# A change to a kernel

A Trainium2 kernel in raw Bass. Each change is traced through the code before it is run; then its result is given, and at the end why.

## The inputs

From the reference program:

~~~python
D_MODEL = 1024
BATCH = 1
SEQ = 512
DEPTH = 2
CHUNK = 64
Q_BLOCK = 128
DSA_Q_BLOCK = 64
ROPE_THETA = 10000.0
HEAD_DIM = 64
LN_EPS = 1e-5
DIFF_HEADS = 4
DIFF_V_DIM = 2 * HEAD_DIM
DSA_HEADS = 8
IDX_HEADS = 4
DSA_TOPK_MAX = 256
IDX_W_SCALE = (IDX_HEADS * HEAD_DIM) ** -0.5
FOX_HEADS = 8
N_BRANCH = 3
BRANCH_WIDTH = 512
N_EXPERTS = 32
N_GROUPS = 4
EXPERTS_PER_GROUP = N_EXPERTS // N_GROUPS
TOP_K = 2
D_EXPERT = 512
MOE_BLOCK = 128
DEEPNORM_ALPHA = (2 * DEPTH) ** 0.25
DEEPNORM_BETA = (8 * DEPTH) ** -0.25
DIFF_QK_WIDTH = DIFF_HEADS * 2 * HEAD_DIM
DIFF_V_WIDTH = DIFF_HEADS * DIFF_V_DIM
DSA_WIDTH = DSA_HEADS * HEAD_DIM
IDX_Q_WIDTH = IDX_HEADS * HEAD_DIM
FOX_WIDTH = FOX_HEADS * HEAD_DIM
IN_SPLITS = (DIFF_QK_WIDTH, DIFF_QK_WIDTH, DIFF_V_WIDTH,
             DSA_WIDTH, DSA_WIDTH, DSA_WIDTH,
             IDX_Q_WIDTH, HEAD_DIM, IDX_HEADS,
             FOX_WIDTH, FOX_WIDTH, FOX_WIDTH, FOX_HEADS,
             N_BRANCH * D_MODEL)
def setup_inputs(seed: int = 0) -> dict:
    key = jax.random.key(seed)
    ks = jax.random.split(key, 20)
    def nrm(k, shape, scale):
        return jax.random.normal(k, shape, jnp.float32) * scale
    x = nrm(ks[0], (BATCH, SEQ, D_MODEL), 1.0)
    offset = jax.random.randint(ks[1], (BATCH, 1), 0, SEQ, dtype=jnp.int32)
    positions = offset + jnp.arange(SEQ, dtype=jnp.int32)[None, :]
    return {
        'x': x,
        'positions': positions,
        'ln_in_g': 1.0 + nrm(ks[2], (D_MODEL,), 0.02),
        'ln_in_b': nrm(ks[3], (D_MODEL,), 0.02),
        'w_in': nrm(ks[4], (DEPTH, D_MODEL, IN_WIDTH), D_MODEL ** -0.5),
        'b_forget': 3.0 + nrm(ks[5], (DEPTH, FOX_HEADS), 0.5),
        'diff_lam': nrm(ks[6], (DEPTH, 4, HEAD_DIM), 0.1),
        'diff_norm_g': 1.0 + nrm(ks[7], (DEPTH, DIFF_V_DIM), 0.02),
        'w_br': nrm(ks[8], (DEPTH, N_BRANCH, BRANCH_WIDTH, D_MODEL),
                    BRANCH_WIDTH ** -0.5 * DEEPNORM_BETA),
        'w_o': nrm(ks[9], (DEPTH, D_MODEL, D_MODEL), D_MODEL ** -0.5 * DEEPNORM_BETA),
        'ln1_g': 1.0 + nrm(ks[10], (DEPTH, D_MODEL), 0.02),
        'ln1_b': nrm(ks[11], (DEPTH, D_MODEL), 0.02),
        'w_router': nrm(ks[12], (D_MODEL, N_EXPERTS), D_MODEL ** -0.5),
        'b_router': nrm(ks[13], (N_EXPERTS,), 0.01),
        'w_gate': nrm(ks[14], (DEPTH, N_EXPERTS, D_MODEL, D_EXPERT), D_MODEL ** -0.5),
        'w_up': nrm(ks[15], (DEPTH, N_EXPERTS, D_MODEL, D_EXPERT), D_MODEL ** -0.5),
        'w_down': nrm(ks[16], (DEPTH, N_EXPERTS, D_EXPERT, D_MODEL),
                      D_EXPERT ** -0.5 * DEEPNORM_BETA),
        'ln2_g': 1.0 + nrm(ks[17], (DEPTH, D_MODEL), 0.02),
        'ln2_b': nrm(ks[18], (DEPTH, D_MODEL), 0.02),
    }
def setup_inputs(seed=0):
    import zlib
    import numpy as np
    out = dict(_drawn_inputs(seed))
    spreads = {}
    factors = {'diff_norm_g': 3.552}
    for name, (base, spread) in spreads.items():
        noise = np.random.default_rng([zlib.crc32(name.encode()), seed]).standard_normal(out[name].shape)
        drawn = base * np.exp(spread * noise) if base else spread * noise
        out[name] = __import__('jax').numpy.asarray(drawn.astype(out[name].dtype))
    for name, factor in factors.items():
        out[name] = (out[name] * factor).astype(out[name].dtype)
    return out
~~~

## The kernel

This version passes the check below. Parts that the changes do not touch are left out, as marked.

~~~python
import math
from contextlib import ExitStack
import numpy as np
import concourse.bass as bass
from concourse import mybir
ALU = mybir.AluOpType
ACT = mybir.ActivationFunctionType
AX = mybir.AxisListType
F32 = mybir.dt.float32
BF16 = mybir.dt.bfloat16
I32 = mybir.dt.int32
F32R = mybir.dt.float32r
# ... lines 13 to 15 left out
NT = T // P
D = 1024
KD = D // P
# ... lines 19 to 34 left out
BW = 512
KB = BW // P
# ... lines 37 to 40 left out
BRANCHES = ("f", "d", "s")
WBR = dict(d=0, s=1, f=2)
PAIRS = 4
NSTEP = PAIRS * NT
NDUO = NSTEP // 2
Q_ORDER = (0, 3, 1, 2)
BR_AT = (3, 4, 5, 6)
# ... lines 48 to 52 left out
NTURN = NEXP // EPT
# ... lines 54 to 70 left out
UNIT = PIECE // 4
# ... lines 72 to 76 left out
    def __init__(self, book, name, sem, turns=NTURN):
        self.book, self.sem, self.turns = book, sem, turns
# ... lines 79 to 81 left out
        book.live[name] = self.n
    def tick(self, key=None, by=1):
        s = self.book.scope
        self.n[s] += by
        if key is not None:
            self.marks[key] = (s, self.n[s])
        return by
# ... lines 89 to 102 left out
    def at(self, key, l=0, i=NTURN - 1):
        s, n = self.marks.get(key, ("pre", 0))
        return self.value(s, n, l, i)
    def start(self, l=0, i=0):
        return self.value(self.book.scope if self.book.scope == "pair" else "layer", 0, l, i)
# ... lines 108 to 111 left out
        self.totals, self.marks, self.live, self.where, self.scope = {}, {}, {}, {}, "pre"
# ... lines 113 to 119 left out
        self.full = Signal(book, f"bank{b}", full)
        self.read = read
def trunk(nc, book, ins, out):
# ... lines 123 to 128 left out
    with ExitStack() as ctx:
# ... lines 130 to 134 left out
        bank = [Bank(book, b, ps[:, b, :], ctx.enter_context(nc.semaphore(f"bank{b}_full")),
                     ctx.enter_context(nc.semaphore(f"bank{b}_read"))) for b in range(8)]
# ... lines 137 to 151 left out
        ident = cf[:, 0:P]
# ... lines 153 to 164 left out
        br = sb("br", [P, NEXP])
# ... lines 166 to 173 left out
        rstd = sb("rstd", [P, NT])
        with nc.sbuf_tensor("scr_r", [P, 18176], F32R) as scr_r:
            pass
        scr = sb("scr", [P, 18176])
# ... lines 178 to 206 left out
        cos, sin = scr[:, 17152:17664], scr[:, 17664:18176]
        onorm = [ptb[:, n, 512:512 + P] for n in range(2)]
        ln_at = dict(ln0=ring[:, MRING, :], ln1=scr[:, 14336:16384], ln2=ring[:, MRING, :])
        ln_params = {key: (at[:, 0:D], at[:, D:2 * D]) for key, at in ln_at.items()}
# ... lines 211 to 289 left out
        h_ready = signal("h_ready")
# ... lines 291 to 307 left out
        y_ready = signal("y_ready")
# ... lines 309 to 312 left out
        wo_ready = signal("wo_ready")
# ... lines 314 to 357 left out
        units = [(name, q) for name in pieces if name[1:] != "br" and name[:2] != "wo" and name != "fv"
# ... lines 359 to 399 left out
        def wait_unit_used(eng, name, q, l):
# ... lines 401 to 403 left out
            else:
                b = book.where.get(key, 0)
                eng.wait_ge(bank[b].full.sem, bank[b].full.at(key, l))
# ... lines 407 to 411 left out
        piece_no = {p_: n for n, p_ in enumerate(PIECES)}
# ... lines 413 to 418 left out
        def heads_of(part, br, n):
            head = part[:, n // NT, :]
            if br == "d":
                return head[:, tok(tile_of(n))]
# ... lines 423 to 429 stand in the diff
            return (4, 6, 0, 2)[t] + half
        def h_bank(key, t, half):
            return 2 * (t % 2) + half if key == "ln1" else c_bank(t, half)
        def width(t):
# ... lines 434 to 438 left out
        def tok(t):
            return slice(t * P, (t + 1) * P)
        def two(q):
            return slice(2 * q * P, 2 * (q + 1) * P)
        def half_rows(q):
            return slice(64 * q, 64 * q + 64)
        with nc.Block() as block:
# ... lines 446 to 456 left out
            def alone(eng):
                eng.sem_inc(idle, 1)
# ... lines 459 to 475 left out
            def _(sp):
# ... lines 477 to 509 left out
                with sp.Fori(0, DEPTH) as l:
                    book.scope = "layer"
                    one = bass.ds(l, 1)
                    def multiplied(key, i=NTURN - 1):
                        b = book.where.get(key, 0)
                        sp.wait_ge(bank[b].full.sem, bank[b].full.at(key, l, i))
                        alone(sp)
                    def released(name):
                        if name in last_reader:
                            multiplied(last_reader[name])
                        elif name == "fv":
                            b = c_bank(NT - 1, 0)
                            sp.wait_ge(bank[b].full.sem, bank[b].full.start(l))
# ... lines 523 to 526 left out
                    for n, name in enumerate(pieces):
# ... lines 528 to 530 left out
                        if n == MRING:
                            sp.wait_ge(h_ready.sem, h_ready.start(l))
# ... lines 533 to 586 left out
                    def gate_up_quarters(e, landed):
# ... lines 588 to 590 left out
                        for q in range(4):
                            cut = slice(q * UNIT, (q + 1) * UNIT)
# ... lines 593 to 620 left out
                    for q in range(4):
                        cut = slice(q * UNIT, (q + 1) * UNIT)
                        sp.dma_start(down_s[:, cut], w_down[one, last].rearrange("o q p c -> p (o q c)")[:, cut]).then_inc(
# ... lines 624 to 651 left out
                for t in range(NT):
                    sp.wait_ge(h_ready.sem, h_ready.at(("ln2", t), DEPTH - 1))
# ... lines 654 to 658 left out
            def _(pe):
                mm = nc.tensor.matmul
                turn = {"pj": 0}
                def free(b, l=0, i=0):
                    pe.wait_ge(bank[b].read, bank[b].full.now(l, i))
                def filled(ins, b, key):
                    book.where[key] = b
                    ins.then_inc(bank[b].full.sem, bank[b].full.tick(key))
# ... lines 667 to 674 stand in the diff
                            kd = 4 * half + k
                            ins = nc.tensor.transpose(bank[b].t[:, k * P:(k + 1) * P],
                                                      h[:, t, kd * P:(kd + 1) * P], ident)
                        filled(ins, b, (key, t, half))
                def split_product(out, a, b, first, last):
                    mm(out, a[0], b[1], start=first, stop=False)
                    mm(out, a[1], b[0], start=False, stop=False)
                    return mm(out, a[0], b[0], start=False, stop=last)
                def unit(name, q, l):
                    pe.wait_ge(lo_ready.sem, lo_ready.start(l) - 1 + q if unit_no[name, q] < 2 else lo_ready.at((name, q), l))
                    parts = [unit_part(part, name, q) for part in (w_hi, w_lo)]
                    return lambda k, c=slice(None): [part[:, k, c] for part in parts]
                def hT(k, c=slice(None)):
                    return hT_hi[:, k, c], hT_lo[:, k, c]
                def values_ahead(key, t, l=0, turn_in=None):
# ... lines 690 to 692 left out
                    for k in range(KD):
# ... lines 694 to 697 left out
                        cut = slice(k % 2 * BW, (k % 2 + 1) * BW)
                        ins = split_product(bank[b].t, hT(k, tok(t)), (fv_hi(k // 2)[:, cut], fv_lo(k // 2)[:, cut]),
                                            k == 0, k == KD - 1)
                    filled(ins, b, ("fv", key, t))
                def project(key, l, name, q, b=None):
                    if b is None:
                        b = turn["pj"] % 4
                        turn["pj"] += 1
                    w = unit(name, q, l)
                    free(b, l)
                    for k in range(KD):
                        ins = split_product(bank[b].t, w(k), hT(k), k == 0, k == KD - 1)
                    filled(ins, b, key)
# ... lines 711 to 717 stand in the diff
                    turn["pj"] += 1
                    free(b, l)
                    for k in range(KD):
                        ins = split_product(bank[b].t[0:KEY_W, :], w(k), hT(k), k == 0, k == KD - 1)
                    filled(ins, b, "ik")
                    for q, key in ((1, "iq0"), (2, "iq1")):
                        project(key, l, "idx", q)
                    project(("fq", 0), l, "fq", 0, 4)
# ... lines 726 to 743 left out
                def queries_keys_values(br, l):
# ... lines 745 to 750 left out
                    first = turn["pj"]
                    turn["pj"] += NT
                    for q in range(4):
                        w = unit(name, q, l)
                        for t in range(NT):
                            b = (first + t) % 4 if t < 2 else (5, 7)[t % 2]
                            if q == 0:
                                free(b, l)
# ... lines 759 to 764 left out
                def attention(br, l):
                    if br == "f":
                        pe.wait_ge(cum_ready.sem, cum_ready.at("cum", l))
                    else:
# ... lines 769 to 780 stand in the diff
                                free(2 * (n % 2) + j, l)
                        for n in duo:
                            p, t = n // NT, tile_of(n)
                            for j in range(2):
                                rows = slice(HD * j, HD * j + HD)
                                mm(bank[2 * (n % 2) + j].t[:, 0:width(t)], qT[rows, p, tok(t)],
# ... lines 787 to 825 left out
                    def values(n):
                        p, t = n // NT, tile_of(n)
                        b = o_bank(br, n)
                        cut = slice(n % 2 * P, (n % 2 + 1) * P)
# ... lines 830 to 855 left out
                    def between(m, part):
                        if m < NDUO:
                            gate_half(2 * m + part)
                        else:
                            for c in (2 * part, 2 * part + 1):
                                widen(br, c, range(KB - 1), l)
                    for m in range(NDUO + 1):
                        now, before, normed = ((2 * m - k, 2 * m - k + 1) for k in (0, 2, 4))
                        if m < NDUO:
                            scores(now)
                        for part in range(2):
                            if m >= 1:
                                turn_probs(before[part])
                            if part and br == "d" and m >= 2:
# ... lines 870 to 886 stand in the diff
                    cut = slice(c * P, (c + 1) * P)
                    for k in parts:
                        b = br_bank(br, c)
                        if k == 0:
                            free(b, l)
                        if c == 0 and k == 0:
                            pe.wait_ge(wbr_ready.sem, wbr_ready.at((br, KB - 1), l))
                            for n in ((NSTEP - NT - 2, NSTEP - NT - 1) if br == "d" else (NSTEP - NT - 1,)):
                                heads_rounded(br, n, l)
                        if c == 0 and k == KB - 1:
                            for n in ((NSTEP - 2, NSTEP - 1) if br == "d" else (NSTEP - 1,)):
                                heads_rounded(br, n, l)
                        ins = split_product(bank[b].t, (wbr_hi(k)[:, cut], wbr_lo(br, k)[:, cut]),
                                            (oT_hi[:, k, :], oT_lo[:, k, :]), k == 0, k == KB - 1)
                    if KB - 1 in parts:
                        filled(ins, b, ("br", br, c))
                def gated_output(br, l):
                    for c in range(4):
                        widen(br, c, (KB - 1,), l)
                    for c in range(4, KD):
                        widen(br, c, range(KB) if br_bank(br, c) < 4 else (KB - 1,), l)
                def output(l):
# ... lines 909 to 926 stand in the diff
                    free(4, l)
                    for t in range(NT - 1):
                        if t:
                            turned(t, l)
                        for k in range(KD):
                            q = NEXP * (k % 4)
# ... lines 933 to 938 stand in the diff
                    alone(pe)
                    for t in range(NT - 1):
                        ins = mm(bank[6].t[:, t * NEXP:(t + 1) * NEXP], aff_parts[:, tok(t)], quarters,
                                 start=True, stop=True)
                    filled(ins, 6, "aff")
                    transpose_tile("ln1", NT - 1, l)
                def one_tile(k, t):
                    return hT_one[t][k // 4][:, tok(k % 4)]
# ... lines 947 to 953 stand in the diff
                        ins = mm(bank[7].t[:, 0:NEXP], one_tile(k, NT - 1), wr[:, k * NEXP:(k + 1) * NEXP],
                                 start=(k == 0), stop=(k == KD - 1))
                    filled(ins, 7, "router")
                    pe.wait_ge(hot_ready.sem, hot_ready.at("hot", l))
                    free(5, l)
                    for t in range(NT + 1):
                        for u in range(min(t + 1, NT)):
                            ins = mm(bank[5].t[:, t * NEXP:(t + 1) * NEXP], tri if u == t else ones, both[:, u, :],
# ... lines 962 to 964 left out
                    free(4, l)
# ... lines 966 to 1018 left out
                def expert_turn(l, i):
                    def piece_landed(e, m):
                        s, n = expert_slot(e, m), piece_no[e, m]
                        pe.wait_ge(land[s].sem, land[s].at(("first", SLOT_ORDER.index(s)), l) + 16 * CUTS_AFTER_FIRST[n])
# ... lines 1023 to 1100 left out
                for b in range(4, 8):
                    pe.sem_inc(bank[b].full.sem, bank[b].full.tick())
                    pe.sem_inc(bank[b].read, 1)
                pe.sem_inc(over_y.sem, over_y.tick())
                count_blocks(pe)
                with pe.Fori(0, DEPTH) as l:
# ... lines 1107 to 1119 left out
                    for b in range(8):
                        pe.wait_ge(bank[b].read, bank[b].full.now(l))
# ... lines 1122 to 1135 left out
            def _(act):
                rope_n = [0]
                split = [0]
                def filled(b, key, l=0, i=NTURN - 1):
                    act.wait_ge(bank[b].full.sem, bank[b].full.at(key, l, i))
                def in_sbuf(b, key, l=0, i=NTURN - 1):
                    act.wait_ge(bank[b].read, bank[b].full.at(key, l, i))
                def copy(dst, b, src, scale=1.0):
                    nc.scalar.activation(dst, src, ACT.Copy, scale=scale).then_inc(bank[b].read, 1)
# ... lines 1145 to 1152 left out
                def split_to(last, l):
                    while split[0] <= unit_no[last]:
                        name, q = units[split[0]]
                        s = in_slot[name]
                        act.wait_ge(land[s].sem, land[s].start(l) if name == "idx" else land[s].at(name, l))
                        if split[0] >= 2:
                            wait_unit_used(act, *units[split[0] - 2], l)
                        nc.scalar.activation(unit_part(w_hi, name, q), raw_unit(name, q), ACT.Copy).then_inc(
                            hi_ready.sem, hi_ready.tick((name, q)))
                        split[0] += 1
# ... lines 1163 to 1179 left out
                def take_z(key, l, scale=1.0, after=None):
# ... lines 1181 to 1191 left out
                    ins.then_inc(bank[b].read, 1)
# ... lines 1193 to 1204 left out
                def plain(key, dst, l, sc):
                    b = book.where.get(key, 0)
# ... lines 1207 to 1212 left out
                    nc.scalar.activation(ffe, ffe, ACT.Exp).then_inc(act_seq.sem, act_seq.tick("ffe"))
                def logarithm(l):
                    act.wait_ge(act_seq.sem, act_seq.at("ffe", l))
# ... lines 1216 to 1221 stand in the diff
                    for what in "qk":
                        for n in range(KB):
                            key = (br + what, n)
                            if key != ("fk", KB - 1):
                                split_to(units[unit_no[key] + 2], l)
                            sc = SCALE if what == "q" else 1.0
                            if br == "f":
                                if key != ("fq", 0):
                                    plain(key, (qT if what == "q" else kT)[:, n, :], l, sc)
                                split_to(units[unit_no[key] + 2], l)
# ... lines 1232 to 1245 left out
                    act.wait_ge(land[s].sem, land[s].at(br + "br", l))
# ... lines 1247 to 1251 left out
                def attention(br, l):
                    first = unit_no[br + "g0", 0]
                    def exps(n):
# ... lines 1255 to 1259 left out
                        for j in range(2):
                            b = 2 * (n % 2) + j
                            nc.scalar.activation(pbuf[:, n % 2, j, 0:W], bank[b].t[:, 0:W], ACT.Exp,
                                                 bias=neg_max[n % 2][:, j:j + 1],
                                                 accum_out=psum_row[n % 2][:, j:j + 1]).then_inc(bank[b].read, 1)
# ... lines 1265 to 1350 left out
                with act.Fori(0, DEPTH) as l:
                    book.scope = "layer"
                    rope_n[0] = 0
                    act.wait_ge(h_ready.sem, h_ready.start(l))
# ... lines 1355 to 1362 left out
                    for t in range(1, NT):
                        for hd in range(IDX_H):
# ... lines 1365 to 1367 left out
                            nc.scalar.activation(relu[m % 2][:, 0:width(t)], bank[hd].t[:, 0:width(t)],
                                                 ACT.Relu).then_inc(bank[hd].read, 1)
# ... lines 1370 to 1374 left out
                    for t in range(NT):
# ... lines 1376 to 1379 left out
                        if t == NT - 2:
# ... lines 1381 to 1384 left out
                            nc.scalar.activation(aff[:, 0:NT - 1, :], bank[6].t[:, 0:(NT - 1) * NEXP].rearrange(
                                "p (t e) -> p t e", e=NEXP), ACT.Sigmoid).then_inc(bank[6].read, 1)
# ... lines 1387 to 1429 left out
            def _(dve):
# ... lines 1431 to 1435 left out
                def filled(b, key, l=0, i=NTURN - 1):
                    dve.wait_ge(bank[b].full.sem, bank[b].full.at(key, l, i))
                def in_sbuf(b, key, l=0, i=NTURN - 1):
                    dve.wait_ge(bank[b].read, bank[b].full.at(key, l, i))
                def split_to(last, l):
                    while split[0] <= unit_no[last]:
                        name, q = units[split[0]]
                        dve.wait_ge(hi_ready.sem, hi_ready.at((name, q), l))
                        V.tensor_tensor(unit_part(w_lo, name, q), raw_unit(name, q),
                                        unit_part(w_hi, name, q).bitcast(F32), ALU.subtract).then_inc(
                            lo_ready.sem, lo_ready.tick((name, q)))
                        split[0] += 1
                def take_hT(key, t, l):
                    for half in range(2):
# ... lines 1450 to 1452 left out
                        V.tensor_tensor(hT_lo[:, dst[0], dst[1]], bank[b].t.rearrange("p (k c) -> p k c", c=P),
                                        hT_hi[:, dst[0], dst[1]].bitcast(F32), ALU.subtract).then_inc(bank[b].read, 1)
                    dve.wait_ge(bank[b].read, bank[b].full.at((key, t, 1), l))
                    dve.wait_ge(bank[b - 1].read, bank[b - 1].full.at((key, t, 0), l))
# ... lines 1457 to 1473 left out
                def moments_done(key, t, l):
# ... lines 1475 to 1479 left out
                    V.tensor_scalar(lameps[:, t:t + 1], moments[:, t, 1:2], EPS, None, ALU.add).then_inc(
                        moments_ready.sem, moments_ready.tick((key, t)))
                def normalise(key, t, l):
                    if t == 0:
                        landed = dict(ln0=ln0_land, ln1=ln_land, ln2=ln2_land)[key]
                        dve.wait_ge(landed.sem, landed.at(key, l))
                    if key == "ln2":
                        for half in range(2):
                            b, cut = c_bank(t, half), slice(half * 512, (half + 1) * 512)
                            V.scalar_tensor_tensor(h[:, t, cut], bank[b].t, moments[:, t, 0:1], ln_params[key][0][:, cut],
                                                   ALU.subtract, ALU.mult).then_inc(bank[b].read, 1)
                        for half in range(2):
                            in_sbuf(c_bank(t, half), ("c", t, half), l)
                    else:
# ... lines 1494 to 1501 stand in the diff
                        half_stats(t, 0)
                    for t in range(NT):
                        mixer_half(t, 1, l)
                        half_stats(t, 1)
                        moments_done("ln1", t, l)
                        normalise("ln1", t, l)
# ... lines 1508 to 1541 left out
                def rope(r, key, src_key, dst, l):
                    zb = book.where.get(src_key, 0)
                    dve.wait_ge(z_ready.sem, z_ready.at(r, l))
                    V.tensor_tensor(r1, z[r % 2], cos, ALU.mult).then_inc(dve_seq.sem, dve_seq.tick())
# ... lines 1546 to 1550 left out
                    V.tensor_tensor(dst, r1, r2, ALU.add).then_inc(roped.sem, roped.tick(("n", r)))
# ... lines 1552 to 1602 left out
                def attention(br, l):
                    first = unit_no[br + "g0", 0]
# ... lines 1605 to 1611 left out
                    def normalise(n):
# ... lines 1613 to 1619 left out
                        if br == "d":
                            link(V.tensor_tensor(rcl[n % 2], r[:, 1:2], neg_lam, ALU.mult), l)
                            link(V.tensor_scalar(pb[1], pb[1], rcl[n % 2], None, ALU.mult), l)
                            V.scalar_tensor_tensor(pb[0], pb[0], r[:, 0:1], pb[1], ALU.mult, ALU.add).then_inc(
# ... lines 1624 to 1628 left out
                    def take_probs(n):
# ... lines 1630 to 1633 left out
                        V.tensor_copy(ptb[:, n % 2, 512:512 + W], bank[5].t[:, 0:W]).then_inc(bank[5].read, 1)
                    def head_norm(n):
# ... lines 1636 to 1638 left out
                        V.scalar_tensor_tensor(onorm[n % 2], bank[b].t[:, 0:P], rms[n % 2], norm_g[:, :], ALU.mult,
                                               ALU.mult).then_inc(bank[b].read, 1)
                    def low_heads(m):
                        b = o_bank(br, m)
                        dve.wait_ge(o_rounded.sem, o_rounded.at((br, m), l))
                        V.tensor_tensor(heads_of(oT_lo, br, m), o_cols(br, m, b), heads_of(oT_hi, br, m).bitcast(F32),
                                        ALU.subtract).then_inc(bank[b].read, 1)
                    def low_branch_weight(k):
                        dve.wait_ge(wbr_rounded.sem, wbr_rounded.at((br, k), l))
                        V.tensor_tensor(wbr_lo(br, k), wbr_raw(br, k), wbr_hi(k).bitcast(F32), ALU.subtract).then_inc(
                            wbr_ready.sem, wbr_ready.tick((br, k)))
                    for m in range(NDUO + 2):
                        now, before, done = ((2 * m - k, 2 * m - k + 1) for k in (0, 2, 4))
                        for part in range(2):
# ... lines 1653 to 1656 left out
                            if part == 0 and br == "s" and m == NDUO:
# ... lines 1658 to 1661 left out
                        if m < NDUO:
                            normalise(now[0])
                        if br != "d" and 1 <= m < NDUO + 1:
                            take_probs(before[1])
                        if m >= 2:
                            for n in done if br == "d" else done[1:]:
                                low_heads(n)
# ... lines 1669 to 1680 stand in the diff
                    dve.wait_ge(wo_rounded.sem, wo_rounded.at((half, k), l))
                    V.tensor_tensor(wo_lo(half, k), wo_raw(half, k), wo_hi(half, k).bitcast(F32),
                                    ALU.subtract).then_inc(wo_ready.sem, wo_ready.tick((half, k)))
                def last_sum(br, l):
                    def low(c):
                        dve.wait_ge(y_rounded.sem, y_rounded.at(c, l))
                        V.tensor_tensor(y_lo[:, c], by_tile(y_sum), y_hi[:, c].bitcast(F32),
                                        ALU.subtract).then_inc(y_ready.sem, y_ready.tick(("y", c)))
                    for c in range(KD):
                        b = br_bank(br, c)
                        dve.wait_ge(gate_ready.sem, gate_ready.at((br, c), l))
                        filled(b, ("br", br, c), l)
                        V.tensor_tensor(by_tile(last_prod), gate[:, c], by_tile(bank[b].t), ALU.mult).then_inc(bank[b].read, 1)
                        if c:
                            low(c - 1)
                            dve.wait_ge(y_ready.sem, y_ready.at(("y", c - 1), l))
                        in_sbuf(b, ("br", br, c), l)
                        V.tensor_tensor(by_tile(y_sum), yT[:, c], by_tile(last_prod), ALU.add).then_inc(
                            y_summed.sem, y_summed.tick(c))
                        dve.wait_ge(y_summed.sem, y_summed.now(l))
                    low(KD - 1)
                    for k in range(KD):
                        low_weight(1, k, l)
# ... lines 1704 to 1710 stand in the diff
                        filled(b, ("br", br, c), l)
                        dst = yT[:, c] if br == BRANCHES[0] else by_tile(prod)
                        V.tensor_tensor(dst, gate[:, c], by_tile(bank[b].t), ALU.mult).then_inc(bank[b].read, 1)
                        in_sbuf(b, ("br", br, c), l)
                        if br != BRANCHES[0]:
                            V.tensor_tensor(yT[:, c], yT[:, c], by_tile(prod), ALU.add).then_inc(
                                y_ready.sem, y_ready.tick("y"))
                            dve.wait_ge(y_ready.sem, y_ready.now(l))
                        if c in (3, 5):
                            split_to(units[first + KD + c // 2], l)
                def mixer_half(t, half, l):
                    filled(4 + t, ("m", t, half), l)
                    hh = h[:, t, half * 512:(half + 1) * 512]
                    V.scalar_tensor_tensor(hh, hh, ALPHA, bank[4 + t].t, ALU.mult, ALU.add).then_inc(
                        bank[4 + t].read, 1)
                    in_sbuf(4 + t, ("m", t, half), l)
                def route(l):
# ... lines 1728 to 1731 left out
                    def choose(a, b):
# ... lines 1733 to 1764 left out
                        V.tensor_tensor(both[:, a:b], hot[:, 0, a:b], hot[:, 1, a:b], ALU.add).then_inc(
# ... lines 1766 to 1781 left out
                    V.tensor_scalar(ovc, bank[5].t[:, P:P + NEXP], -0.5 - 0.5 * C, 1.0 / C, ALU.add, ALU.mult).then_inc(
# ... lines 1783 to 1787 left out
                    V.scalar_tensor_tensor(first_idx, bank[4].t[:, 0:1], half_less, first_empty, ALU.add, ALU.add).then_inc(
# ... lines 1789 to 1822 left out
                def schedule(l):
# ... lines 1824 to 1832 left out
                    V.tensor_scalar(norm_g[:, :], ident, ALPHA, None, ALU.mult).then_inc(
                        alpha_ready.sem, alpha_ready.tick("alpha"))
                def indices(l):
# ... lines 1836 to 1839 left out
                    V.scalar_tensor_tensor(y_at, at, half_less, empty, ALU.add, ALU.add).then_inc(bank[5].read, 1)
                    in_sbuf(5, "places", l)
                    V.tensor_tensor(x_idx, y_at, second, ALU.add).then_inc(index_ready.sem, index_ready.tick("x"))
# ... lines 1843 to 1856 left out
                with dve.Fori(0, DEPTH) as l:
# ... lines 1858 to 1860 left out
                    for r, (key, dst) in enumerate((("ik", ikT), ("iq0", iqT[:, 0, :]), ("iq1", iqT[:, 1, :]))):
                        split_to(units[r + 2], l)
                        rope(r, key, key, dst, l)
                        if key == "iq0":
# ... lines 1865 to 1867 left out
                            V.tensor_scalar(ffx, bank[b_iw].t[FFT:FFT + 8, :], b_f[FFT:FFT + 8, 0:1], None,
                                            ALU.add).then_inc(bank[b_iw].read, 1)
# ... lines 1870 to 1874 left out
                    for m in range(8):
                        split_to(units[unit_no["fq", 2] + m], l)
                        if m == 0:
# ... lines 1878 to 1880 left out
                            V.tensor_reduce(lamw[:, 2:4], pairs[:, :, 0, :], AX.X, ALU.add).then_inc(
                                lam_prod.sem, lam_prod.tick("lam"))
                            forget_parts(l)
                        if m == 3:
                            forget_sums(l)
                            split_to(units[unit_no["fq", 2] + m + 1], l)
                            lambdas(l)
                        pick_keys(l, 3 * m // 2, 3 * (m + 1) // 2)
# ... lines 1889 to 1894 stand in the diff
                                    rope(r, (br_ + what, n), (br_ + what, n), dst[:, n, :], l)
                                    r += 1
                                    m = (28 if br_ == "d" else 40) + n + (0 if what == "q" else KB)
                                    pick_keys(l, m, m + 1)
                            for n, unit in enumerate(((br_ + "v", 2), (br_ + "v", 3), (br_ + "g0", 0), (br_ + "g0", 1))):
                                if br_ == "d":
                                    pick_keys(l, 36 + n, 37 + n)
                                split_to(unit, l)
                        attention(br_, l)
                        if br_ == BRANCHES[-1]:
                            last_sum(br_, l)
# ... lines 1906 to 1909 left out
                    def rows(e, i=0):
                        n = e % 2
                        filled(n, ("x", e), l, i)
                        V.tensor_copy(xT[n], bank[n].t.rearrange("p (k c) -> p k c", c=C)).then_inc(bank[n].read, 1)
# ... lines 1914 to 1916 left out
                    with dve.Fori(0, NTURN) as i:
                        book.scope = "pair"
                        def hidden(e):
# ... lines 1920 to 1922 left out
                            V.tensor_tensor(hid[n], act_g[n], bank[b].t[C:2 * C, :], ALU.mult).then_inc(bank[b].read, 1)
# ... lines 1924 to 1956 left out
            def _(pool):
# ... lines 1958 to 1961 left out
                def inverse_root(key, t, l):
                        pool.wait_ge(moments_ready.sem, moments_ready.at((key, t), l))
                        alone(pool)
                        G.tensor_tensor(rstd[:, t:t + 1], lameps[:, t:t + 1], m_half, ALU.pow).then_inc(
# ... lines 1966 to 2018 left out
                with pool.Fori(0, DEPTH) as l:
                    book.scope = "layer"
                    for n in range(NSTEP):
                        pool.wait_ge(ssq_ready.sem, ssq_ready.at(n, l))
                        alone(pool)
                        G.tensor_scalar(rms_t[n % 2], ssq[n % 2], 1.0 / P, EPS, ALU.mult, ALU.add).then_inc(
# ... lines 2025 to 2029 left out
                    for n in (NSTEP - 2, NSTEP - 1):
                        b = o_bank("s", n)
                        pool.wait_ge(bank[b].full.sem, bank[b].full.at(("o", "s", n), l))
                        alone(pool)
                    norm_params("ln1", ln1_g, ln1_b, l)
                    for t in range(NT):
                        inverse_root("ln1", t, l)
                        pool.wait_ge(h_ready.sem, h_ready.at(("ln1", t), l))
# ... lines 2038 to 2042 left out
                    pool.wait_ge(bank[4].read, bank[4].full.at("first", l))
# ... lines 2044 to 2048 left out
                    with pool.Fori(0, NTURN) as i:
                        book.scope = "pair"
                        def next_rows(e):
                            full = bank[e % 2].full
                            pool.wait_ge(full.sem, full.at(("x", e), l, i) if e else full.start(l, i))
                            alone(pool)
                            gather_rows(e % 2, xin_land[e % 2], "x", x_idx[:, e + 2:e + 3])
                        def store(e):
                            n = e % 2
                            pool.wait_ge(bank[6 + n].read, bank[6 + n].full.at(("y", e), l, i))
# ... lines 2059 to 2072 left out
                    pool.wait_ge(bank[0].full.sem, bank[0].full.at(("x", EPT - 2), l))
# ... lines 2074 to 2122 left out
    book = Book()
# ... lines 2124 to 2133 left out
~~~

## The check

Each version is built for the chip and then run in the instruction-level simulator with its race detector on. The run must end, and the outputs must be finite and agree with the reference within bounds. A version can fail by a data race, a semaphore race, a deadlock, NaN or inf, wrong values, a read of memory that it has not written, or a refusal by the build. The simulator fills memory that was never written with NaN and refuses most reads of bytes that still belong to an earlier tile. The race detector takes semaphore waits and drains, with what follows from them, as order. Queue order serves between TensorE's matmuls and transposes, except in the row-tile case below; on another engine it does not order a compute instruction's write after an earlier compute instruction's read, whatever the distance. It also counts as data races, when nothing orders them, two engines on one PSUM bank and 32-partition quadrant, reads included; two matmuls from different row tiles of one tiling mode into one bank and quadrant; and two Pool instructions in which different Q7 cores both read or both write the same 16 partitions, the cores being counted from each operand's start partition. A wait on an engine's compute instruction covers its earlier compute instructions. Most reads of SBUF or PSUM bytes last written under another tensor's name are refused, padding included.

## Change 1, to the kernel above

~~~diff
--- before.py
+++ after.py
@@ -423,7 +423,7 @@
             one, two_ = tile_of(n - 1), tile_of(n)
             return head.rearrange("p (n t) -> p n t", n=NT)[:, one:two_ + 1:two_ - one, :]
         def br_bank(br, c):
-            return 6 if (br, c) == (BRANCHES[-1], 4) else c % 4
+            return 6 if br != BRANCHES[0] and c == 4 else c % 4
         def pt_bank(br, j):
             return 4 if br == "d" else 4 + j
         def c_bank(t, half):
@@ -667,8 +667,10 @@
                 def in_sbuf(b, key, l=0, i=NTURN - 1):
                     pe.wait_ge(bank[b].read, bank[b].full.at(key, l, i))
                 def transpose_tile(key, t, l=0):
-                    pe.wait_ge(h_ready.sem, h_ready.at((key, t), l))
+                    pe.wait_ge(h_ready.sem, h_ready.at((key, t, 0) if (key, t) == ("ln1", NT - 1) else (key, t), l))
                     for half in range(2):
+                        if half and (key, t) == ("ln1", NT - 1):
+                            pe.wait_ge(h_ready.sem, h_ready.at((key, t), l))
                         b = h_bank(key, t, half)
                         free(b, l)
                         for k in range(4):
@@ -711,7 +713,7 @@
                 def projected(keys, l, name, first=0):
                     for n, key in enumerate(keys):
                         if n >= first:
-                            project(key, l, name, n)
+                            project(key, l, name, n, 5 if key == ("fk", KB - 1) else None)
                 def index_logits(l):
                     w = unit("idx", 0, l)
                     b = turn["pj"] % 4
@@ -769,12 +771,13 @@
                         pe.wait_ge(roped.sem, roped.at((br + "k", KB - 1), l))
                     if br == "s":
                         pe.wait_ge(keep_ready.sem, keep_ready.at("keep", l))
-                    for t in range(NT):
-                        if br == "f":
-                            b = c_bank(t, 0)
-                            pe.wait_ge(bank[b].read, bank[b].full.start(l))
-                        else:
-                            in_sbuf(book.where[(br + "v", t)], (br + "v", t), l)
+                    def values_in_sbuf():
+                        for t in range(NT):
+                            if br == "f":
+                                b = c_bank(t, 0)
+                                pe.wait_ge(bank[b].read, bank[b].full.start(l))
+                            else:
+                                in_sbuf(book.where[(br + "v", t)], (br + "v", t), l)
                     def scores(duo):
                         for n in duo:
                             for j in range(2):
@@ -870,17 +873,19 @@
                                 for n in normed:
                                     turn_normed(n)
                             between(m, part)
+                        if m == 1:
+                            values_in_sbuf()
                         if m >= 1:
                             for n in before:
                                 values(n)
                     if br != "s":
                         after = BRANCHES[BRANCHES.index(br) + 1] + "q"
                         project((after, 0), l, after, 0, 4)
-                    else:
-                        widen(br, 4, range(KB - 1), l)
                     if br == "d":
                         for n in (NSTEP - 2, NSTEP - 1):
                             turn_normed(n)
+                    if br != "f":
+                        widen(br, 4, range(KB - 1), l)
                 def heads_rounded(br, n, l):
                     in_sbuf(o_bank(br, n), ("on", n) if br == "d" else ("o", br, n), l)
                 def widen(br, c, parts, l):
@@ -909,18 +914,26 @@
                     def product(t, half, k):
                         return split_product(bank[4 + t].t, (y_hi[:, k, t, :], y_lo[:, k, t, :]),
                                              (wo_hi(half, k), wo_lo(half, k)), k == 0, k == KD - 1)
+                    def products(t, half, blocks):
+                        if blocks[0] == 0:
+                            free(4 + t, l)
+                        for k in blocks:
+                            if t == 0:
+                                pe.wait_ge(wo_ready.sem, wo_ready.at((half, k), l))
+                                alone(pe)
+                            if t == 0 and half == 0:
+                                pe.wait_ge(y_ready.sem, y_ready.at(("y", k), l))
+                                alone(pe)
+                            ins = product(t, half, k)
+                        if blocks[-1] == KD - 1:
+                            filled(ins, 4 + t, ("m", t, half))
+                    for blocks in (range(KD - 2), range(KD - 2, KD)):
+                        for t in range(2):
+                            products(t, 0, blocks)
                     for half in range(2):
                         for t in range(NT):
-                            free(4 + t, l)
-                            for k in range(KD):
-                                if t == 0:
-                                    pe.wait_ge(wo_ready.sem, wo_ready.at((half, k), l))
-                                    alone(pe)
-                                if t == 0 and half == 0:
-                                    pe.wait_ge(y_ready.sem, y_ready.at(("y", k), l))
-                                    alone(pe)
-                                ins = product(t, half, k)
-                            filled(ins, 4 + t, ("m", t, half))
+                            if half or t >= 2:
+                                products(t, half, range(KD))
                             if half and t >= 2:
                                 transpose_tile("ln1", t - 2, l)
                     transpose_tile("ln1", NT - 2, l)
@@ -933,6 +946,7 @@
                             ins = mm(bank[4].t[q:q + NEXP, tok(t)], wr[:, k * NEXP:(k + 1) * NEXP], one_tile(k, t),
                                      start=(k < 4), stop=(k >= 4))
                     filled(ins, 4, "router before")
+                    constant_product(l)
                     in_sbuf(4, "router before", l)
                     alone(pe)
                     free(6, l)
@@ -947,7 +961,11 @@
                 def turned(t, l):
                     for half in range(2):
                         in_sbuf(2 * (t % 2) + half, ("ln1", t, half), l)
+                def constant_product(l):
+                    free(5, l)
+                    mm(bank[5].t, ident, cos, start=True, stop=True)
                 def route(l):
+                    constant_product(l)
                     turned(NT - 1, l)
                     free(7, l)
                     for k in range(KD):
@@ -1216,6 +1234,7 @@
                     nc.scalar.activation(ffe, ffe, ACT.Ln, bias=1.0).then_inc(ffl_ready.sem, ffl_ready.tick("ffl"))
                 def take_projections(br, l):
                     if br != "f":
+                        split_to((br + "q", 3), l)
                         for c in (KD - 2, KD - 1):
                             before = BRANCHES[BRANCHES.index(br) - 1]
                             in_sbuf(c % 4, ("br", before, c), l)
@@ -1494,8 +1513,11 @@
                         link(V.scalar_tensor_tensor(h[:, t, :], h[:, t, :], moments[:, t, 0:1], ln_params[key][0],
                                                     ALU.subtract, ALU.mult), l)
                     dve.wait_ge(rstd_ready.sem, rstd_ready.at((key, t), l))
-                    V.scalar_tensor_tensor(h[:, t, :], h[:, t, :], rstd[:, t:t + 1], ln_params[key][1],
-                                           ALU.mult, ALU.add).then_inc(h_ready.sem, h_ready.tick((key, t)))
+                    cuts = [slice(0, 512), slice(512, D)] if (key, t) == ("ln1", NT - 1) else [slice(0, D)]
+                    for n, cut in enumerate(cuts):
+                        V.scalar_tensor_tensor(h[:, t, cut], h[:, t, cut], rstd[:, t:t + 1], ln_params[key][1][:, cut],
+                                               ALU.mult, ALU.add).then_inc(
+                            h_ready.sem, h_ready.tick((key, t) if n == len(cuts) - 1 else (key, t, 0)))
                 def mixer_norm(l):
                     for t in range(NT):
                         mixer_half(t, 0, l)
@@ -1669,12 +1691,16 @@
                         if br == "s" and m == NDUO:
                             for k in (6, 7):
                                 low_weight(0, k, l)
-                        if 1 <= m < NDUO:
+                        if m - 1 == BR_AT[-1]:
+                            low_branch_weight(KB - 1)
+                        elif 1 <= m:
                             split_to(units[first + min(m + 1, KD - 1 if br == "s" else KD)], l)
                         if m < NDUO:
                             normalise(now[1])
-                        if m - 1 in BR_AT:
+                        if m - 1 in BR_AT[:-1]:
                             low_branch_weight(BR_AT.index(m - 1))
+                        if m == NDUO - 1:
+                            split_to(units[first + (KD - 1 if br == "s" else KD)], l)
                         if br == "f" and m < NDUO:
                             pick_keys(l, 12 + m, 13 + m)
                 def low_weight(half, k, l):
@@ -1704,7 +1730,7 @@
                 def gated_sum(br, l):
                     first = unit_no[br + "g0", 0]
                     for c in range(KD):
-                        b = c % 4
+                        b = br_bank(br, c)
                         if br == "f":
                             pick_keys(l, 20 + c, 21 + c)
                         dve.wait_ge(gate_ready.sem, gate_ready.at((br, c), l))
@@ -1889,6 +1915,7 @@
                     r = 3
                     for br_ in BRANCHES:
                         if br_ != "f":
+                            split_to((br_ + "q", 3), l)
                             for what, dst in (("q", qT), ("k", kT)):
                                 for n in range(KB):
                                     split_to(units[unit_no[br_ + what, n] + 2], l)
~~~

### Trace

1. Hunks in order.
 - `br_bank`: branch "d", c=4 moves from bank 0 to bank 6.
 - `transpose_tile`: the last "ln1" tile waits per half on `h_ready`.
 - `projected`: ("fk", 3) goes to bank 5, so `turn["pj"]` advances once less.
 - PE `attention`: the V waits move to m=1. "d" also runs `widen(br, 4, range(KB-1))` early.
 - `output`: m(0,0) and m(1,0) are interleaved in banks 4 and 5.
 - `constant_product`: two unread matmuls into bank 5, reading `ident` and `cos`.
 - ACT and DVE: `split_to((br+"q",3))` runs before the q loop.
 - DVE `normalise`: the last "ln1" tile is cut in two.
 - DVE `attention`: `low_branch_weight(3)` and a split swap places at m=7.
 - `gated_sum`: bank taken from `br_bank`.

2. Bank 6 for ("d", 4). Does every reader follow? DVE `gated_sum` now uses `b = br_bank(br, c)` for `filled`, for the multiply that increments `bank[b].read`, and for `in_sbuf`. ACT's `in_sbuf(c % 4, ("br", before, c))` uses only c=6 and 7, unchanged in banks 2 and 3; both follow c=4 on DVE, so that wait also covers the c=4 reads.
 On PE, `widen("d", 4, range(3))` does `free(6, l)`, starts at k=0 and adds k=1, 2. `gated_output` then gives c=4 only `(KB - 1,)`, because `br_bank` is 6 and not below 4; k=3 stops and fills. Between the parts come only c=0..3 with k=3, in banks 0..3. No other `start` hits bank 6 while the group is open.

3. Operands of that early widen: are wbr k=0..2 and the heads ready? At m=NDUO, `between` ran `widen(br, 0, ...)`, which waits for `wbr_ready.at((br, KB - 1))` and for heads NSTEP-NT-2 and NSTEP-NT-1 (10 and 11). k=0..2 reads heads 0..11, so PE already holds those waits.
 Can `free(6, l)` block for ever? Its last fill there is the gate product of c=7, which ACT copies at m=7 and which needs nothing PE issues later. The widen follows `turn_normed(14)` and `turn_normed(15)`, and DVE's m=9 `low_heads` needs nothing PE issues later. Closed by that order.

4. ("fk", 3) in bank 5. `project` with b=5 does `free(5, l)` and sets `book.where`; ACT `plain` reads `book.where.get(key, 0)`, so the bank follows. Formerly the `free` of banks 0..3 in `scores` also proved that kT[:, 3] was written. Does anything prove it now?
 kT p=3 is read at n=12, that is m=6. For "f", `pt_bank` is 4 + j, so bank 5 takes transposed probabilities from m=1; DVE's `take_probs` reads bank 5 there. That bank cannot be refilled without PE waiting for ACT's read of fk3 (the `turn_probs` body is left out). ("fk", 2) and everything earlier on ACT is covered by `free` of banks 0..3 before the first score. The suspicion closes on the `pt_bank` line.

5. Shift of `turn["pj"]`. The counter is set back to 0 after each branch, so dq1..3 take banks 0, 1, 2, dk0..3 take 3, 0, 1, 2, and dv starts at 7 (banks 3, 0, 5, 7). Every one calls `free` and records `where`. The sk and sv banks do not shift. Other users of the counter may be left out; correctness rests on `free` and `where`, not on the number.

6. Early q3 split. ACT first waits `wait_unit_used` of q1, a full bank from PE's project of dq1. Is there a cycle? PE needs lo of q1, which DVE splits in `gated_sum` at c=3 (first+9), and a free bank: for "d" bank 0, last held by ("br","f",4), read by DVE before it leaves `gated_sum`. For "s" the bank is 0, last held by ("br","d",0). DVE reaches its own q3 split only after `gated_sum`.
 ACT blocks before `take_z`, but PE's q1 needs nothing from `take_z`, since q0 sits in bank 4. No cycle. The w_hi overwrite follows the q1 wait, and DVE's w_lo overwrite follows `hi_ready.at((name, q))`, which carries it. Later calls of `split_to` up to q3 find `split[0]` past it.

7. V waits moved to m=1. `values_in_sbuf()` stands before the first `values(n)`, which is also under `m >= 1`. Did the old position protect scores(0), turn_probs or gate_half? q and k for "d" and "s" come from `roped`; the four score banks are each freed before their matmuls. The moved wait tests a read count that later fills can only raise, and those fills follow `free`. For "f" the test is `full.start(l)`, long met. Closed.

8. DVE attention. The m=1..6 splits are unchanged: first+2..first+7. At m=7 the order becomes `low_branch_weight(3)`, `normalise(15)`, `split_to(units[first+8])` (first+7 for "s"). At m=8 and 9 the `elif` is a no-op, as `split[0]` is past. k=0..2 still come at m=4, 5, 6.
 Question: can `wbr_rounded` for k=3 depend on `normalise(15)`? ACT's rounding loop is left out. The printed DVE condition is `m - 1 in BR_AT`, one turn behind the constant, which fits a rounding at ACT's m=6, before exps(15). The buffers of `wbr_lo` are also left out, so neither fact is decided here.
 Moving the split later cannot starve `normalise(15)`. PE needs unit first+8 only after its loop, and DVE issues that split at the end of m=7.

9. `output`. Blocks 0..5 for t=0 then t=1, next 6..7 for both. Banks 4 and 5 are separate and each starts at k=0 and stops at k=7. The waits on `wo_ready` and `y_ready` sit on t=0 per k, ahead of t=1 for the same k. The later loop skips t<2 for half 0, so no product repeats and each `filled` occurs once. DVE's `mixer_half(t, 0)` meets marks in order. `free(5)` earlier needs only old probability reads. Two groups open at once lie in different banks, so by the Trainium skill's PSUM page neither `first_mm` clears the other's bits.

10. Split h tile. The first cut ticks ("ln1", 3, 0), the second ("ln1", 3). Transposes with half=0 read columns 0..511, half=1 reads 512..1023 after the second wait. The two DVE writes are disjoint and each reads only its own columns, linked and guarded by `rstd_ready` as before. Pool still waits for the final mark. The added tick enters the totals through `Signal.tick`.

11. `constant_product`. Output [128, 512] F32 is one 2 KiB bank; `ident` is [128, 128] and `cos` [128, 512], both F32 in SBUF: legal sizes. The first call's `free(5)` waits for DVE's read of ("m", 1, 1), which DVE does before the "ln1" tiles 1 and 2, which PE has already transposed. The second call has PE as the only intervening writer, and the hot products overwrite bank 5 before its next `filled`, so no reader sees the dummy alone.
 Is `cos` alive? It lies at scr 17152:17664, past the printed ln1 parameters ending at 16384, and `rope` read it under the same name; PE has waited `roped`, so the write precedes. Whether left-out lines reuse those columns between rope and here is not shown. No printed line overwrites it.

12. Weighing. No printed line yields a cycle, an unordered access or a wrong accumulation. The riskiest new accesses are the unread matmul from `cos`, ordered by `free(5)` and the earlier `roped` wait, and the earlier `low_branch_weight(3)`, whose ACT partner is left out but whose one-turn lag in `BR_AT` favours it. The fk3 move closes on bank 5 being freed for the probabilities. The forecast is a pass, with residual doubt on those left-out lines.

Verdict before the run: it passes the check (chance of passing: 75 in 100).

### Result

The version passed the check. It also gave the right result on a Trainium2 chip.

## Why change 1 passed

A near version failed with a data race:

~~~text
RaceCondition: Single-core race (core 0)
READ(scr) without proper synchronization with prior op WRITE(scr) which is DVE instruction #452, but this READ is only synchronized with DVE instructions through #450.
Prior Instruction I-11823 : DVE TensorTensor wait:S[bank0_full]>=0 out=[dt.float32@scr_set+13312:[[18176, 128], [1, 512]]] in=[dt.float32@ring_set+12800:[[16384, 128], [1024, 4], [1, 128]], dt.float32@ps_set:[[4096, 128], [1, 512]]] op=AluOpType.mult  update:S[bank0_read]++1
[cut]
~~~

From that version to this one:

~~~diff
--- before.py
+++ after.py
@@ -1731,5 +1731,5 @@
                     first = unit_no[br + "g0", 0]
                     for c in range(KD):
-                        b = c % 4
+                        b = br_bank(br, c)
                         if br == "f":
                             pick_keys(l, 20 + c, 21 + c)
~~~

The place where the near version broke is DVE `gated_sum` for branch "d" at c=4. After change 1 `br_bank("d", 4)` returns 6, so PE fills bank 6 and `filled(ins, b, ...)` records the key in that bank's signal only. The consumer holds together because `b = br_bank(br, c)` gives the fill wait, the PSUM operand, the `bank[b].read` increment and `in_sbuf` the same bank.

The near version kept `b = c % 4`, that is bank 0. `marks.get(key, ("pre", 0))` finds no such key there, and the message prints the result: `wait:S[bank0_full]>=0`, which passes at once. The same lookup leaves `in_sbuf` without force, although that wait is what orders the multiply's write of `prod` before the add that reads it. The message names the write, I-11823, into `scr_set+13312`; the unsynchronised READ(scr) is likely that add, since the reader's line is cut. The race was reported first; the multiply also read bank 0 in place of bank 6, a wrong operand whose effect was not run.

The deciding rule comes from the code (a missing mark means zero) together with the message. In the kernel before the change, bank 0 really was the bank of ("d", 4), so `c % 4` agreed with PE.

The trace in hindsight. The forecast was right. Step 2 decided it: it followed the bank through `filled`, the multiply, `bank[b].read` and `in_sbuf`, though it did not say that a bank mismatch turns the waits into waits for 0. 

Steps 3, 4, 8 and 11 leaned on left-out lines: `o_bank` and `turn_normed`, the `turn_probs` body, ACT's rounding loop and `wbr_lo`, and possible reuse of the `cos` columns. The pass shows that no fault was detected there in the simulator; the chip run gave the right result.

To carry over. When a bank-choosing function such as `br_bank` changes, check that the consumer takes its fill wait, operand, read increment and `in_sbuf` from that same function. Here a key looked up on the wrong bank's signal gives a wait for 0 and no error at build.
